# A change to a kernel

A Trainium2 kernel in raw Bass. Each change is traced through the code before it is run; then its result is given, and at the end why.

## The inputs

From the reference program:

~~~python
D_MODEL = 1024
BATCH = 1
SEQ = 512
DEPTH = 2
N_Q_HEADS = 8
N_KV_HEADS = 2
HEAD_DIM = 64
Q_GROUP = N_Q_HEADS // N_KV_HEADS
WINDOW = 128
BLOCK = 128
ROPE_THETA = 500000.0
ROT_DIM = HEAD_DIM // 4
ATTN_WIDTH = N_Q_HEADS * HEAD_DIM
KV_WIDTH = N_KV_HEADS * HEAD_DIM
NEG_INF = -1e30
CONV_WIDTH = D_MODEL // 2
CONV_K = 3
SSM_WIDTH = D_MODEL // 2
SSM_GROUP = 16
SSM_GROUPS = SSM_WIDTH // SSM_GROUP
SSM_STATE = 64
DT_MIN = 1e-3
DT_MAX = 1e-1
N_BRANCH = 3
GATE_WIDTH = N_BRANCH * D_MODEL
FFN_HIDDEN = -(-8 * D_MODEL // (3 * 256)) * 256
NORM_EPS = 1e-6
IN_SIZES = (ATTN_WIDTH, KV_WIDTH, KV_WIDTH, CONV_WIDTH, CONV_WIDTH, CONV_WIDTH, SSM_WIDTH, GATE_WIDTH)
IN_COLS = sum(IN_SIZES)
IN_SPLITS = tuple(int(v) for v in np.cumsum(IN_SIZES)[:-1])
DEPTH_2 = 1
ROPE_THETA_2 = 10000.0
EPS = 1e-6
ATTN_SCALE = HEAD_DIM ** -0.5
Q_BLOCK = 128
DSA_HEADS = 8
DSA_Q_RANK = 256
DSA_KV_RANK = 128
IDX_HEADS = 8
IDX_DIM = 64
DSA_TOPK_MAX = 256
NSA_HEADS = 8
CMP_BLOCK = 32
def setup_inputs(seed=0):
    out = dict(first_inputs(seed))
    for name, value in second_inputs(seed + 1).items():
        if name != "x":
            out[name + "_2"] = value
    return out
def setup_inputs(seed=0):
    import zlib
    import numpy as np
    out = dict(_drawn_inputs(seed))
    spreads = {}
    factors = {'b_gate': 5.421,
     'attn_sinks': 5.668,
     'ssm_a_re': 8.0,
     'ssm_b_re': 3.407,
     'ssm_b_im': 3.439,
     'ssm_c_re': 3.399,
     'ssm_c_im': 3.379,
     'ssm_log_dt': 2.7,
     'norm1_g_2': 3.794,
     'dsa_cq_g_2': 5.085,
     'dsa_ckv_g_2': 8.0,
     'idx_k_ln_g_2': 5.493,
     'idx_k_ln_b_2': 6.147,
     'dsa_qn_g_2': 8.0,
     'dsa_kn_g_2': 8.0,
     'nsa_cmp_pe_2': 8.0,
     'nsa_qn_g_2': 8.0,
     'nsa_kn_g_2': 8.0,
     'norm2_g_2': 8.0,
     'mem_norm_g_2': 8.0,
     'xq_norm_g_2': 8.0,
     'xk_norm_g_2': 8.0,
     'norm3_g_2': 9.64}
    for name, (base, spread) in spreads.items():
        noise = np.random.default_rng([zlib.crc32(name.encode()), seed]).standard_normal(out[name].shape)
        drawn = base * np.exp(spread * noise) if base else spread * noise
        out[name] = __import__('jax').numpy.asarray(drawn.astype(out[name].dtype))
    for name, factor in factors.items():
        out[name] = (out[name] * factor).astype(out[name].dtype)
    return out
~~~

## The kernel

This version passes the check below. Parts that the changes do not touch are left out, as marked.

~~~python
import math
from contextlib import ExitStack
import concourse.bass as bass
import numpy as np
from concourse import mybir
F32 = mybir.dt.float32
F32R = mybir.dt.float32r
ALU = mybir.AluOpType
ACT = mybir.ActivationFunctionType
AX_X = mybir.AxisListType.X
P = 128
SEQ = 512
NB = SEQ // P
# ... lines 14 to 16 left out
HEAD = 64
# ... lines 18 to 20 left out
FFN_CHUNKS = [(0, 8), (8, 8), (16, 6)]
# ... lines 22 to 29 left out
SSM_C = SEQ // SSM_T
SSM_G = P // SSM_H
SSM_GROUPS = 4 * SSM_G
SSM_BC = 4 * SSM_G * SSM_H
SSM_PARAMS = 3 * SSM_GROUPS + 4 * SSM_BC
CMP_N, CMP_L, CMP_STRIDE = 31, 32, 16
TOPK = 128
IDX_SCALE = 8 ** -0.5 * 64 ** -0.5
MEM = 256
UNITS_SW = 16
XHEADS = 4
RAW_SLOTS = 3
SPLIT_SLOTS = 3
GEMM_BANKS = 3
UNSCALED = 2
PROJECTIONS = [("p2", "cq0"), ("p2", "cq1"), ("p2", "ki"), ("p2", "ckv"), ("p2", "wg"),
# ... lines 46 to 56 left out
def mixer_plan(l):
    first = [("u", l, i) for i in range(4)] + [("q", l, 0), ("q", l, 1), ("v", l, 0), ("rot", l, 0), ("vt", l)]
# ... lines 59 to 65 left out
    for key in first:
        if key[0] not in ("rot", "vt"):
# ... lines 68 to 75 left out
    def step(unit):
        return [("unit", unit)] if unit <= UNITS_SW + 1 else []
    def scale(unit):
        return [("scale", unit)] if unit < UNITS_SW else []
    job = lambda kind, i: [("job", (kind, l, i))]
    for i in (2, 3):
        for kind in ("g1", "co"):
# ... lines 83 to 88 left out
    for n, (gate, out, i) in enumerate(pairs):
# ... lines 90 to 94 left out
        else:
            plan += job(out, i)
    plan += step(unit) + job("g0", 0) + step(unit + 1) + job("ao", 0)
    for i in range(1, KD):
        plan += job("g0", i) + job("ao", i)
# ... lines 100 to 112 stand in the diff
        for c, (t0, nt) in enumerate(FFN_CHUNKS):
            for t in range(t0, t0 + nt):
                jobs += [(("gt", l, t), 8, SEQ, "dve"), (("up", l, t), 8, SEQ, "dve")]
            jobs += [(("fo", l, c, i), nt, SEQ, "dve") for i in range(KD)]
    for key in PROJECTIONS:
        jobs += [(m, 8, MEM, "act") for m in MEMORY_AT.get(key, [])]
        K = {"kvd": 1, "kd": 1, "iq": 2, "uq": 2}.get(key[0], 8)
# ... lines 120 to 128 left out
    kind = key[0]
# ... lines 130 to 133 left out
    if kind in ("u", "k", "v", "cc", "cx", "cb"):
        return cols(w["w_in"][key[1]], W_IN_COLS[kind] + P * key[2])
    if kind in ("g0", "g1", "g2"):
# ... lines 137 to 149 left out
    if kind in ("gt", "up"):
# ... lines 151 to 177 left out
    if kind in ("xk", "xv", "xq", "xo"):
# ... lines 179 to 186 left out
    at, n = {}, 0
# ... lines 188 to 194 left out
        at[name] = (n, c)
# ... lines 196 to 198 left out
    at, n = param_columns()
    out = np.zeros((P, n), np.float32)
    def put(key, a):
        c, m = at[key]
        out[:, c:c + m] = a
# ... lines 204 to 235 left out
def pack_ssm(w):
    out = np.zeros((DEPTH, P, SSM_PARAMS), np.float32)
    for l in range(DEPTH):
        rdt = [w["ssm_a_re"][l].T, w["ssm_a_im"][l].T, np.broadcast_to(w["ssm_log_dt"][l], (SSM_STATE, SSM_GROUPS))]
        top, low = list(rdt), list(rdt)
        for ft in range(FEATURE_TILES):
            g = slice(ft * SSM_G, (ft + 1) * SSM_G)
            br, bi = (w[n][l, g].transpose(1, 0, 2).reshape(SSM_STATE, -1) for n in ("ssm_b_re", "ssm_b_im"))
            cr, ci = (w[n][l, g].transpose(2, 0, 1).reshape(SSM_STATE, -1) for n in ("ssm_c_re", "ssm_c_im"))
            top += [br, bi, cr, ci]
# ... lines 246 to 252 stand in the diff
                  ("cmp_add", NB * CMP_N), ("cmp_mul", NB * CMP_N)):
    CONST_AT[_name] = _n
    _n += _c
CONST_N = _n
def constants():
    c = np.zeros((P, CONST_N), np.float32)
    second = np.zeros((P, 2 * SEQ), np.float32)
    def put(name, a):
        a = np.asarray(a, np.float32).reshape(P, -1)
        c[:, CONST_AT[name]:CONST_AT[name] + a.shape[1]] = a
    put("ident", np.eye(P))
    put("ones", np.full((P, P), 1.0 / D_MODEL))
    put("blk", np.kron(np.eye(2), np.full((HEAD, HEAD), 1.0 / HEAD)))
    def rotation(half):
# ... lines 267 to 276 stand in the diff
        inv = np.float32(theta) ** (-np.arange(half, dtype=np.float32) / np.float32(half))
        if width == 16:
            inv = np.float32(theta) ** (-np.arange(0, 16, 2, dtype=np.float32) / np.float32(16))
        ang = (pos[:, None] * inv.astype(np.float32)[None, :]).astype(np.float32).astype(np.float64)
# ... lines 281 to 287 stand in the diff
    put("S1", b)
# ... lines 289 to 301 left out
def units_sw(l):
    out = []
    for b in range(NB):
        for j in range(4):
            out.append(dict(kind="sw", l=l, b=b, j=j, W=P if b == 0 else 2 * P, k0=0 if b == 0 else (b - 1) * P,
                            first=True, last=True))
# ... lines 308 to 313 left out
        out.append(dict(kind="slc", b=b, j=j, W=(b + 1) * P, k0=0, first=True, last=False))
        if j == 0:
            out.append(dict(kind="cmp", b=b, j=None, W=4 * CMP_N, k0=0, first=False, last=False))
        out.append(dict(kind="win", b=b, j=j, W=(b + 1) * P, k0=0, first=False, last=True))
# ... lines 318 to 322 left out
    for kind, make in (("nsa", units_nsa), ("dsa", units_dsa)):
# ... lines 324 to 337 left out
    def done(self, ins, sem=None):
        sem = sem or self.chain
# ... lines 340 to 342 left out
def block_program(nc, wstream, params, ssmp, cmpw, consts, rope2, xT, memT, outT):
    jobs = job_plan()
    weights = [j for j in jobs if j[1]]
    offset, number, taken = {}, {}, {}
    tile_of = {key: n for n, (key, *_) in enumerate(weights)}
    at = 0
    free_count = {"act": 0, "dve": 0}
    for n, (key, K, N, who) in enumerate(jobs):
# ... lines 351 to 358 left out
    with ctx:
        def sem(name):
            return ctx.enter_context(nc.semaphore(name))
        base = (nc.sbuf_base + 63) // 64 * 64
        cursor = [base]
        def place(name, shape, dt, at=None):
# ... lines 365 to 369 left out
        X, _ = place("x", [P, KD, SEQ], F32)
# ... lines 371 to 376 left out
        R, _ = place("work_m", [P, 2 * KD * SEQ], F32, at=m_at)
        R2, _ = place("work_b", [P, 24 * SEQ], F32, at=b_at)
        raw, _ = place("w_raw", [P, RAW_SLOTS, 8 * P], F32)
        Wh, _ = place("w_hi", [P, SPLIT_SLOTS, 8, P], F32R)
        Wl, _ = place("w_lo", [P, SPLIT_SLOTS, 8, P], F32R)
        CON, _ = place("consts", [P, CONST_N], F32)
        PAR, _ = place("params", [P, npar], F32)
# ... lines 384 to 387 left out
        tmp, _ = place("tmp", [P, 3, SEQ], F32)
        rawt, _ = place("raw_tile", [P, 2, SEQ], F32)
# ... lines 390 to 393 left out
        TS, _ = place("small_work", [P, 4448], F32)
        assert cursor[0] <= nc.sbuf_usable_end, (cursor[0], nc.sbuf_usable_end)
        psG = ctx.enter_context(nc.psum_tensor("psG", [P, GEMM_BANKS, SEQ], F32))
        psS = ctx.enter_context(nc.psum_tensor("psS", [P, 2, SEQ], F32))
        psT = ctx.enter_context(nc.psum_tensor("psT", [P, 2, SEQ], F32))
        psO = ctx.enter_context(nc.psum_tensor("psO", [P, SEQ], F32))
# ... lines 400 to 406 stand in the diff
            return PAR[:, c + i:c + i + n]
        eps, sgn, J = par("eps"), par("sgn"), par("J", 0, 9)
        s_raw = [sem(f"weights_landed{i}") for i in range(RAW_SLOTS)]
        s_hi = sem("weights_hi")
        s_split = sem("weights_split")
        s_job = sem("product_done")
        s_took = {"act": sem("product_taken_act"), "dve": sem("product_taken_dve")}
        s_mats = sem("matrices_landed")
        s_in, s_par, s_ssm0, s_rope2 = (sem(n + "_landed") for n in ("consts", "params", "ssm_eigen", "rope2"))
        s_x = [sem(f"x_landed{i}") for i in range(4)]
        s_mem = sem("memory_landed")
        s_ssmp = [sem("ssm_params_landed0"), sem("ssm_params_landed1")]
        s_toep, s_w2 = sem("toeplitz_landed"), sem("swapped_w_landed")
        s_cw = sem("cmp_weights_landed")
        s_out = sem("out_landed")
        c_act, c_dve, c_pool = sem("act_chain"), sem("dve_chain"), sem("pool_chain")
        s_sqk, s_sqm, s_ms, s_sd = sem("squares"), sem("squares_summed"), sem("mean_square"), sem("norm_root")
        s_dg, s_rr = sem("inverse_root_diagonal"), sem("inverse_root_spread")
        s_xs, s_hh, s_h, s_hp = sem("x_scaled"), sem("h_hi_ready"), sem("h_lo_ready_dve"), sem("h_lo_ready_pool")
        s_m, s_kx, s_kxsq, s_kxms, s_xtr, s_vx = (sem("mem_" + n) for n in (
            "h_ready", "keys_raw", "keys_squared", "keys_mean", "values_transposed", "values_ready"))
        s_xtr_in = sem("mem_values_raw")
        s_kxsd, s_kxn, s_norm = sem("mem_keys_root"), sem("mem_keys_ready"), sem("prob_factor")
        s_gh, s_gl, s_read = sem("raw_h_hi_ready"), sem("raw_h_lo_ready"), sem("raw_h_read")
        s_rs, s_xms, s_hsq = sem("inverse_root_copied"), sem("query_mean_scaled"), sem("hidden_hi_ready")
        s_sqk1, s_sqm1, s_var = sem("squares_scaled"), sem("squares_scaled_summed"), sem("norm1_variance")
        s_y, s_fin = sem("final_x_ready"), sem("final_norm")
# ... lines 434 to 440 stand in the diff
        s_silu, s_hid = sem("silu"), sem("hidden")
        s_sc, s_masked, s_neg, s_exp = sem("scores"), sem("masked"), sem("neg_max"), sem("exped")
        s_prob, s_cprob, s_tr, s_pt, s_pv, s_oe = (sem(x) for x in ("probs", "cmp_probs", "probs_t", "probs_t_sb", "pv", "attn_out"))
        s_is, s_ir, s_ia, s_sel = sem("idx_scores"), sem("idx_relu"), sem("idx_added"), sem("selected")
        s_p = {n: sem("post_" + n) for n in ("raw", "cmpin", "cmpo", "cmean", "cen", "sqa", "sqd", "mean", "sd",
# ... lines 446 to 455 left out
        qT1, kT1, vt1 = work(R, 0, [P, 4, SEQ]), work(R, 2048, [P, SEQ]), work(R, 2560, [P, NB, P])
# ... lines 457 to 474 left out
        half = [slice(SSM_C, 2 * SSM_C), slice(0, SSM_C)]
        Y2 = [R2[half[0], 11264:11776].rearrange("p (j x) -> p j x", x=P // 2),
              sqr[half[1], 1, :].rearrange("p (j x) -> p j x", x=P // 2)]
        GR = SSM_GROUPS
# ... lines 479 to 491 left out
        qn, qd, qi = (work(R, 2048 * i, [P, 4, SEQ]) for i in range(3))
# ... lines 493 to 508 left out
        qx, kx, vx = work(R2, 0, [P, 4, SEQ]), work(TS, 1100, [P, XHEADS, MEM]), work(TS, 2124, [P, 2, XHEADS * P])
# ... lines 510 to 532 left out
        def score_banks(u):
            if u["kind"] == "sw":
                return psS[:, :, 0:u["W"]]
            if u["kind"] == "x":
                return psS[:, u["n"] % 2, :].rearrange("p (a w) -> p a w", a=2)
            return psG[:, 0:2, 0:u["W"]] if u["n"] % 2 else psS[:, :, 0:u["W"]]
        def transpose_banks(u):
            n = u["n"]
# ... lines 541 to 546 stand in the diff
            kind = key[0]
            if kind == "glu":
# ... lines 549 to 598 left out
        def description(key):
            kind, name = key[0], key[1] if len(key) > 1 else None
            if kind == "p2":
                return {"kc": ("cmpk", ("nkn", 0), kc), "vc": ("cmpv", None, None), "cq0": ("lat", None, 0),
                        "cq1": ("lat2", None, 1), "ckv": ("lat1", None, 2), "wg": ("tokwg", None, None),
                        "vs": ("tok", None, vs), "vw": ("tok", None, vw), "ki": ("ln", None, ki),
                        "ks": ("rms", ("nkn", 1), ks), "kw": ("rms", ("nkn", 2), kw),
                        }.get(name) or ("qrms", ("nqn", 0), qn[:, int(name[2])], int(name[2]))
            return {"kvd": lambda: ("tokd", None, None), "kd": lambda: ("rms", ("dkn", 0), kd),
                    "iq": lambda: ("rope", None, qi[:, name]), "uq": lambda: ("qrms", ("dqn", 0), qd[:, name], 4 + name),
# ... lines 609 to 615 stand in the diff
            posts.append(dict(key=key, kind=kind, gain=gain, dest=dest, i=len(posts), tile=tile[0] if tile else None))
        by_key = {p["key"]: p for p in posts}
        block2_posts, x_posts = posts[:len(PROJECTIONS)], posts[len(PROJECTIONS):]
# ... lines 619 to 627 left out
        def step(p, *names_):
            for n_ in names_:
                tally[n_] += 1
                p[n_] = tally[n_]
# ... lines 632 to 635 left out
        for ps in (block2_posts, x_posts):
            for new, old in waves(ps):
# ... lines 638 to 642 left out
                for p, phase in old:
                    if phase in ("cmp", "cmean"):
                        step(p, "cmpo" if phase == "cmp" else "cmean", "cen")
                        if p["kind"] != "cmpv":
                            square_place(p)
                            step(p, "sqd")
                    elif phase == "mean":
# ... lines 650 to 657 stand in the diff
                    step(new, "cmpin")
        pairs = [(b, h) for b in reversed(range(1, NB)) for h in range(0, 8, 2)]
        steps = [(b, r) for b in reversed(range(1, NB)) for r in range(8, 8 + TOPK // 8)]
        pair_of, weighted_of, steps_of = {}, {}, {}
        done, chosen = [], 0
# ... lines 663 to 675 left out
                    pair_of[s_] = b, h
        assert len(done) == len(pairs) and len(steps) - chosen <= sum(len(units["nsa", b]) for b in range(NB))
# ... lines 678 to 683 stand in the diff
        def _(sp_eng):
            for i in range(4):
                sp_eng.dma_start(X[:, 2 * i:2 * i + 2, :], xT[:, 2 * i:2 * i + 2, :]).then_inc(s_x[i], 16)
            for n, (key, K, N, who) in enumerate(weights):
                if n >= RAW_SLOTS:
                    sp_eng.wait_ge(s_split, n - RAW_SLOTS + 1)
                src = wstream[offset[key]:offset[key] + K * P * P].rearrange("(p f) -> p f", p=P)
                sp_eng.dma_start(raw[:, n % RAW_SLOTS, 0:K * P], src).then_inc(s_raw[n % RAW_SLOTS], 16)
# ... lines 692 to 697 left out
        def _(pool):
            def split_weights(n):
                key, K, N, who = weights[n]
# ... lines 701 to 705 left out
                for at in range(0, K * P, piece):
                    c = slice(at, at + piece)
                    ins = pool.tensor_tensor(lo[:, c], w[:, c], hi[:, c].bitcast(F32), ALU.subtract)
# ... lines 709 to 713 left out
            def scale_probs(u):
                p, _ = probs(u)
                st = stats(u)
                pool.wait_ge(s_norm, u["v"] - units2[0]["v"] + 1)
                for a in range(2):
                    gate = 1.0
                    if u["kind"] != "dsa":
                        c = 3 * (u["j"] + 4 * a) + (1 if u["kind"] == "slc" else 2)
# ... lines 722 to 727 stand in the diff
                if n == tile_of["out2", 0] + SPLIT_SLOTS:
                    for u in units2:
                        if u["kind"] != "cmp":
# ... lines 731 to 734 left out
        def _(pe):
            def free_bank(key):
                n = number[key]
                if n >= GEMM_BANKS:
                    last = jobs[n - GEMM_BANKS][0]
                    who, count = taken[last]
                    pe.wait_ge(s_took[who], count)
                    if last[0] == "xq":
                        pe.wait_ge(s_xms, last[1] + 1)
                return psG[:, n % GEMM_BANKS, 0:jobs[n][2]]
            def product(key, between=None, reads=None):
                w = tile_of[key]
                K = weights[w][1]
                pe.wait_ge(s_split, w + 1)
                out = free_bank(key)
                for k in range(K):
                    if between and k in between:
                        square_mean(between[k])
                    hi, lo = moving(key, k)
                    for need in h_need(key, k):
                        pe.wait_ge(*need)
                    whi, wlo = Wh[:, w % SPLIT_SLOTS, k, :], Wl[:, w % SPLIT_SLOTS, k, :]
                    pe.matmul(out, whi, hi, start=(k == 0), stop=False)
                    pe.matmul(out, whi, lo, start=False, stop=False)
                    ins = pe.matmul(out, wlo, hi, start=False, stop=(k == K - 1))
                    if reads and k < K - 1:
                        ins.then_inc(s_read, 1)
                ins.then_inc(s_job, 1)
# ... lines 763 to 905 left out
            def unit_transpose(u):
# ... lines 907 to 921 left out
                for a in range(2):
                    for i, m in key_blocks(u):
                        ins = pe.transpose(out[0:m, a, i * P:(i + 1) * P], p[:, a, i * P:i * P + m], ident)
                ins.then_inc(s_tr, 1)
            def unit_pv(u):
                n, kind, b, j = u["n"], u["kind"], u["b"], u["j"]
# ... lines 928 to 941 stand in the diff
                if kind == "win":
# ... lines 943 to 967 left out
            def attention(us, side=None):
# ... lines 969 to 978 left out
                        unit_pv(us[i - 1])
# ... lines 980 to 1000 stand in the diff
                    if i:
                        unit_pv(us[i - 1])
                unit_pv(us[-1])
            def unit_step(l, i):
# ... lines 1005 to 1007 left out
                if 0 <= i < UNITS_SW:
# ... lines 1009 to 1018 stand in the diff
                for b in range(NB):
                    ins = pe.transpose(out[:, b * P:(b + 1) * P], tmp[:, 2, b * P:(b + 1) * P], ident)
                ins.then_inc(s_vt, 1)
            def phase_of(p, phase, heads_done=0):
                kind = p["kind"]
                N = CMP_N if kind == "cmpk" and phase != "cmp" else SEQ
                rt = cmpt[:, 0] if kind == "cmpk" else raws[p["i"] % 4][:, 0:N]
                sq = tmp[:, p.get("sq_at", 0), 0:N]
                if phase == "cmp":
# ... lines 1028 to 1032 left out
                    pe.wait_ge(s_vx, XHEADS)
# ... lines 1034 to 1040 left out
                elif phase == "cmean":
                    pe.wait_ge(s_p["raw"], p["raw"])
                    pe.wait_ge(s_kxsd, XHEADS)
                    pe.matmul(psT[:, 0, 0:N], blk, rt, start=True, stop=True).then_inc(s_p["cmean"], 1)
                elif phase == "mean":
# ... lines 1046 to 1049 left out
                    if p["sd"] > 1:
                        pe.wait_ge(s_p["sd"], p["sd"] - 1)
                    if kind == "lat2":
                        pe.matmul(psT[:, 1, 0:N], ones, tmp[:, posts[p["i"] - 1]["sq_at"], 0:N], start=True, stop=False)
                        pe.matmul(psT[:, 1, 0:N], ones, sq, start=False, stop=True).then_inc(s_p["mean"], 1)
                    else:
                        m = ones if kind == "lat1" else blk
# ... lines 1057 to 1081 stand in the diff
                    else:
                        pe.wait_ge(s_p["raw"], p["raw"])
# ... lines 1084 to 1137 left out
            for l in range(DEPTH):
                for what, key in mixer_plan(l):
# ... lines 1140 to 1144 left out
                    elif key == ("u", l, UNSCALED - 1):
                        product(key, reads=True)
                    elif what == "unit":
                        unit_step(l, key)
# ... lines 1149 to 1155 stand in the diff
                        product(key)
                for i in range(KD):
                    product(("mix", l, i))
# ... lines 1159 to 1189 left out
        def _(act):
# ... lines 1191 to 1198 left out
            def from_bank(key):
                n = number[key]
                act.wait_ge(s_job, tile_of[key] + 1)
                return psG[:, n % GEMM_BANKS, 0:jobs[n][2]]
            def round_weights(n):
                if n >= len(weights):
                    return
                K = weights[n][1]
# ... lines 1207 to 1382 left out
            def take(p):
                bank = from_bank(p["key"])
                rt = raws[p["i"] % 4]
                if p["i"] >= 4:
                    prev = posts[p["i"] - 4]
                    if prev["kind"] == "lat":
                        prev = posts[p["i"] - 3]
                    for n in (("cmpin",) if "cmpin" in prev else ("out", "toksb")):
# ... lines 1391 to 1400 stand in the diff
                    do(act.activation(tmp[:, p["sq_at"], :], bank, ACT.Square), s_took["act"])
                    act.sem_inc(s_p["sqa"], 1)
# ... lines 1403 to 1408 stand in the diff
                N = CMP_N if kind == "cmpk" else SEQ
                if phase == "mean":
                    act.wait_ge(s_p["mean"], p["mean"])
                    if p["sd"] > 2:
                        q = next(q for q in posts if q.get("sd") == p["sd"] - 2)
                        act.wait_ge(s_p["qn" if "qn" in q else "out"], q["qn" if "qn" in q else "out"])
                    scale = {"lat2": 4.0, "lat1": 8.0}.get(kind, 1.0)
                    do(act.activation(roots[p["sd"] % 2][:, 0:N], psT[:, 1, 0:N], ACT.Sqrt, bias=eps, scale=scale), s_p["sd"])
                elif phase == "query":
                    act.wait_ge(s_p["mean"], p["mean"])
                    if kind == "qrms":
                        src = psT[:, 1, 0:2 * NB].rearrange("p (b h) -> p b h", h=2)
                        do(act.activation(qs[:, p["tile"]], src, ACT.Sqrt, bias=eps), s_p["sd"])
                    else:
                        act.wait_ge(s_xms, p["tile"] + 1)
                        do(act.activation(xs[:, p["tile"]], xs[:, p["tile"]], ACT.Sqrt, bias=eps, scale=8.0), s_p["sd"])
                elif phase == "tok":
                    act.wait_ge(s_p["tok"], p["tok"])
                    t = psS[:, 0, :].rearrange("p (b c) -> p b c", c=P)
                    if kind == "tok":
                        do(act.activation(p["dest"], t, ACT.Copy), s_p["toksb"])
                    elif kind == "tokd":
                        do(act.activation(vd, t[:, :, HEAD:P], ACT.Copy), s_p["toksb"])
                    elif kind == "tokwg":
                        do(act.activation(wtok[:, :, :], t[:, :, 0:8], ACT.Copy, scale=IDX_SCALE))
                        do(act.activation(gtok[:, :, :], t[:, :, 104:128], ACT.Sigmoid), s_p["toksb"])
                    elif kind == "cmpv":
                        for i in range(4):
                            do(act.activation(vc[:, i], psS[:, 0, 0:P], ACT.Copy, scale=par("quad", i)),
                               s_p["toksb"] if i == 3 else None)
            def project(ps):
                for s_, (new, old) in enumerate(waves(ps)):
# ... lines 1441 to 1462 left out
                    if ps is block2_posts and s_ in pair_of:
                        b, h = pair_of[s_]
# ... lines 1465 to 1482 stand in the diff
            def memory_keys_take(j):
                bank = from_bank(("xk", j))
                do(act.activation(kx[:, j], bank, ACT.Copy), s_kx)
# ... lines 1486 to 1488 left out
                act.sem_inc(s_kxsq, 1)
# ... lines 1490 to 1493 left out
            def memory_values_take(j):
                bank = from_bank(("xv", j))
# ... lines 1496 to 1498 left out
                act.sem_inc(s_xtr_in, 1)
                round_after(("xv", j))
            def memory_values_copy(j):
                act.wait_ge(s_xtr, j + 1)
                src = psO[:, 0:MEM].rearrange("p (b c) -> p b c", c=P)
# ... lines 1504 to 1510 left out
            def take_mixer(key):
# ... lines 1512 to 1516 left out
                elif kind in ("q", "k"):
                    r = l * 5 + (key[2] if kind == "q" else 4)
                    bank = from_bank(key)
                    if r >= 2:
# ... lines 1521 to 1527 stand in the diff
                elif kind == "vt":
                    act.wait_ge(s_vt, l + 1)
                    bank = psG[:, number[key] % GEMM_BANKS, :]
                    do(act.activation(vt1[:, :, :].rearrange("p a b -> p (a b)"), bank, ACT.Copy), s_took["act"])
                    act.sem_inc(s_vtok, 1)
                elif kind == "cc":
                    bank = from_bank(key)
                    i = key[2]
                    act.wait_ge(*((s_cy, 4 * l + i) if i else (s_rope, 5 * (l + 1))))
                    do(act.activation(tmp[:, 0, :], bank, ACT.Copy), s_took["act"])
                elif kind == "glu":
                    bank = from_bank(key)
# ... lines 1540 to 1542 left out
                elif kind in ("g0", "g1", "g2"):
                    bank = from_bank(key)
# ... lines 1545 to 1550 left out
            for l in range(DEPTH):
# ... lines 1552 to 1570 left out
                else:
                    at = CONST_AT["C1"]
                    act.dma_start(CON[:, at:at + 2 * SEQ], consts[:, at:at + 2 * SEQ]).then_inc(s_in, 16)
# ... lines 1574 to 1621 left out
        def _(dve):
# ... lines 1623 to 1628 left out
            def tt(out, a, b, op, s=None):
                do(dve.tensor_tensor(out, a, b, op), s)
# ... lines 1631 to 1902 left out
            def unit_scale(u):
                n, kind, b, j = u["n"], u["kind"], u["b"], u["j"]
                st = stats(u)
# ... lines 1906 to 1926 left out
            def unit_out(u):
                if not u["last"]:
                    return
                kind, b, j = u["kind"], u["b"], u["j"]
# ... lines 1931 to 1937 stand in the diff
                    return
                hi, lo, t = {"sw": (Bh, Bl, j), "dsa": (Hh, Hl, j)}.get(kind, (Hh, Hl, 4 + j))
                do(dve.tensor_copy(hi[:, t, q], psO[:, 0:P]))
# ... lines 1941 to 1952 left out
            def take_mixer(key):
                kind, l = key[0], key[1]
                if kind == "u" and key[2] < UNSCALED:
                    tt(uT[:, key[2]], from_bank(key), rinv, ALU.mult, s_took["dve"])
                elif kind == "rot":
# ... lines 1958 to 1968 stand in the diff
                    tt(zc[:, 2:], from_bank(key), tmp[:, 0, :], ALU.mult, s_took["dve"])
                    y = tmp[:, 1, :]
# ... lines 1971 to 1978 left out
                elif kind == "glu":
                    i = key[2]
                    dve.wait_ge(s_took["act"], taken[key][1])
                    stt(tmp[:, 1, :], tmp[:, 0, :], 1.0, ysf[:, i], ALU.add, ALU.mult)
                    split(Bh[:, 8 + i], Bl[:, 8 + i], tmp[:, 1, :], v["glu_out"])
                elif kind in ("co", "so", "ao"):
# ... lines 1985 to 1987 left out
                    bank = from_bank(key)
                    dve.wait_ge(s_took["act"], taken[gate][1])
                    g = rawt[:, n % 2, :]
                    if kind == "co":
                        stt(partial[i], g, 1.0, bank, ALU.add, ALU.mult, s_took["dve"])
                        dve.sem_inc(s_sig, 1)
                    else:
                        stt(tmp[:, 0, :], g, 1.0, bank, ALU.add, ALU.mult, s_took["dve"])
                        dve.sem_inc(s_sig, 1)
                        dest = partial[i] if kind == "so" else tmp[:, 0, :]
# ... lines 1998 to 2018 left out
            def attention(us, side=None):
# ... lines 2020 to 2025 left out
                for i, u in enumerate(us):
# ... lines 2027 to 2032 left out
                    if side:
# ... lines 2034 to 2039 stand in the diff
                rt = cmpt[:, 0] if kind == "cmpk" else raws[p["i"] % 4]
                if phase in ("cmp", "cmean"):
# ... lines 2042 to 2049 left out
                    else:
                        dve.wait_ge(s_p["cmean"], p["cmean"])
                        tt(rt, rt, psT[:, 0, 0:N], ALU.subtract, s_p["cen"])
                    if kind != "cmpv":
                        if p["sq_wait"]:
                            dve.wait_ge(s_p["mean"], p["sq_wait"]["mean"])
                        tt(tmp[:, p["sq_at"], 0:N], rt, rt, ALU.mult, s_p["sqd"])
                elif phase == "mean":
                    r = roots[p["sd"] % 2][:, 0:N]
                    dve.wait_ge(s_p["sd"], p["sd"])
                    do(dve.reciprocal(r, r))
                    if kind in ("lat1", "lat2"):
                        tiles = [(0, posts[p["i"] - 1]), (1, p)] if kind == "lat2" else [(2, p)]
                        for n, (i, q) in enumerate(tiles):
                            gain = par("cq", i) if kind == "lat2" else par("ckv")
                            stt(tmp[:, 2, :], raws[q["i"] % 4], gain, r, ALU.mult, ALU.mult)
                            split(Bh[:, 8 + i], Bl[:, 8 + i], tmp[:, 2, :], s_p["out"] if n == len(tiles) - 1 else None)
# ... lines 2067 to 2076 stand in the diff
                        dve.wait_ge(s_p["mean"], p["mean"])
                        tt(pos, query_mean_bank(p)[:, 0:NB], root_sq[:, :], ALU.mult, s_xms)
                    dve.wait_ge(s_p["sd"], p["sd"])
                    do(dve.reciprocal(pos, pos))
                    if kind == "xqrms":
                        tt(pos, pos, root_tok[:, 0], ALU.mult)
# ... lines 2083 to 2092 stand in the diff
                        C, S = (a[:, CMP_L - 1::CMP_STRIDE] for a in (C, S))
                    dest = p["dest"]
                    dve.wait_ge(s_p["rot"], p["rot"])
# ... lines 2096 to 2098 left out
            def windows(p):
                i = 0 if p["kind"] == "cmpk" else 1
                dve.wait_ge(s_p["raw"], p["raw"])
                if i:
                    dve.wait_ge(s_p["cmpo"], i)
                for l0 in (0, CMP_STRIDE):
                    src = raws[p["i"] % 4][:, l0:l0 + CMP_STRIDE * CMP_N].rearrange("p (n l) -> p l n", l=CMP_STRIDE)
# ... lines 2106 to 2112 left out
            def project(ps):
                for s_, (new, old) in enumerate(waves(ps)):
# ... lines 2115 to 2123 left out
                        windows(new)
                    if ps is block2_posts:
# ... lines 2126 to 2144 stand in the diff
                unit_out(us[-1])
            dve.wait_ge(s_par, 16)
# ... lines 2147 to 2233 left out
    for key, K, _, _ in (job for job in job_plan() if job[1]):
# ... lines 2235 to 2253 left out
~~~

## The check

Each version is built for the chip and then run in the instruction-level simulator with its race detector on. The run must end, and the outputs must be finite and agree with the reference within bounds. A version can fail by a data race, a semaphore race, a deadlock, NaN or inf, wrong values, a read of memory that it has not written, or a refusal by the build. The simulator fills memory that was never written with NaN and refuses most reads of bytes that still belong to an earlier tile. The race detector takes semaphore waits and drains, with what follows from them, as order. Queue order serves between TensorE's matmuls and transposes, except in the row-tile case below; on another engine it does not order a compute instruction's write after an earlier compute instruction's read, whatever the distance. It also counts as data races, when nothing orders them, two engines on one PSUM bank and 32-partition quadrant, reads included; two matmuls from different row tiles of one tiling mode into one bank and quadrant; and two Pool instructions in which different Q7 cores both read or both write the same 16 partitions, the cores being counted from each operand's start partition. A wait on an engine's compute instruction covers its earlier compute instructions. Most reads of SBUF or PSUM bytes last written under another tensor's name are refused, padding included.

## Change 1, to the kernel above

~~~diff
--- before.py
+++ after.py
@@ -100,13 +100,13 @@
     assert t == SSM_LAST + 1 and unit + 1 >= UNITS_SW + 1
     return plan
 def job_plan():
-    shape = {"u": (8, "act"), "q": (8, "act"), "k": (8, "act"), "v": (8, "act"), "rot": (0, "dve"), "vt": (0, "act"),
+    shape = {"u": (8, "act"), "q": (8, "act"), "k": (8, "act"), "v": (8, "act"), "vt": (0, "act"),
              "cc": (8, "act"), "cx": (8, "dve"), "cb": (8, "dve"), "glu": (4, "act"), "g0": (8, "act"), "g1": (8, "act"),
              "g2": (8, "act"), "ao": (4, "dve"), "co": (4, "dve"), "so": (4, "dve")}
     jobs = []
     for l in range(DEPTH):
         for what, key in mixer_plan(l):
-            if what == "job":
+            if what == "job" and key[0] != "rot":
                 late = key[0] == "u" and key[2] < UNSCALED
                 jobs.append((key, shape[key[0]][0], SEQ, "dve" if late else shape[key[0]][1]))
         jobs += [(("mix", l, i), 8, SEQ, "dve") for i in range(KD)]
@@ -246,7 +246,7 @@
             low += [bi, br, ci, cr]
         out[l] = np.concatenate([np.concatenate(top, 1), np.concatenate(low, 1)])
     return out
-CONST_MATS = ("ident", "ones", "blk", "rot1", "rot2")
+CONST_MATS = ("ident", "ones", "blk", "rot2")
 CONST_AT = {n: i * P for i, n in enumerate(CONST_MATS)}
 MATS_N = _n = len(CONST_MATS) * P
 for _name, _c in (("C1", SEQ), ("S1", SEQ), ("sw", 2 * P), ("mk", SEQ),
@@ -267,10 +267,9 @@
         r = np.zeros((P, P))
         for base in (0, HEAD):
             for d in range(half):
-                r[base + d + half, base + d] = -1.0
+                r[base + d + half, base + d] = 1.0
                 r[base + d, base + d + half] = 1.0
         return r
-    put("rot1", rotation(8))
     put("rot2", rotation(32))
     def tables(theta, half, width):
         pos = np.arange(SEQ, dtype=np.float32)
@@ -281,7 +280,7 @@
         co, si = np.cos(ang).T, np.sin(ang).T
         ct, st = np.ones((HEAD, SEQ)), np.zeros((HEAD, SEQ))
         ct[:half], ct[half:2 * half] = co, co
-        st[:half], st[half:2 * half] = si, si
+        st[:half], st[half:2 * half] = -si, si
         return np.concatenate([ct, ct]), np.concatenate([st, st])
     a, b = tables(500000.0, 8, 16)
     put("C1", a)
@@ -400,7 +399,7 @@
         def con(name, n, rows=P):
             return CON[0:rows, CONST_AT[name]:CONST_AT[name] + n]
         ident, ones, blk = con("ident", P), con("ones", P), con("blk", P)
-        rots = {1: con("rot1", P), 2: con("rot2", P)}
+        halves_swapped = con("rot2", P)
         tabs = con("C1", SEQ), con("S1", SEQ)
         def par(key, i=0, n=1):
             c, _ = pcol[key]
@@ -434,7 +433,9 @@
         names = ("dt args coef wb w1 g_out g_sb wbt wt_sb u2 u2_sb ug ug_sb e z yc yc_sb yt ypre ys "
                  "ysplit glu_out toep_clear").split()
         v = {n: sem("ssm_" + n) for n in names}
-        s_rawt, s_rot, s_rope = sem("rope_in"), sem("rotated"), sem("roped")
+        s_rope, s_cleared = sem("roped"), sem("rope_out_cleared")
+        s_swap = [sem(f"halves_swapped{i}") for i in range(2)]
+        s_swap2 = [sem(f"halves_swapped_block2_{i}") for i in range(4)]
         s_vraw, s_vt, s_vtok = sem("v_raw"), sem("v_transposed"), sem("v_tok")
         s_cc, s_cy = sem("conv_cc"), sem("conv_y")
         s_sig, s_merged = sem("gate_sigmoid"), sem("merged")
@@ -541,6 +542,8 @@
             if narrow(u):
                 return psT[:, n % 2, :].rearrange("p (a w) -> p a w", a=2)
             return psT[:, :, :]
+        def x_out_bank(u):
+            return psG[:, number["xq", 1] % GEMM_BANKS, :] if u["n"] % 2 else psO
         def key_blocks(u):
             return [(i, P) for i in range(u["W"] // P)]
         def moving(key, k):
@@ -609,7 +612,7 @@
                     "xq": lambda: ("xqrms", ("xqn", 0), qx[:, name], name)}[kind]()
         PHASES = {"cmpk": ("", "", "cmp", "mean", "rot"), "cmpv": ("", "", "cmp", "tok"), "lat": ("",), "lat2": ("", "mean"),
                   "lat1": ("", "mean"), "tokwg": ("", "tok"), "tok": ("", "tok"), "tokd": ("", "tok"),
-                  "ln": ("", "cmean", "mean", "rot"), "rms": ("", "mean", "rot"), "rope": ("", "rot"), "qrms": ("", "query"), "xqrms": ("", "query")}
+                  "ln": ("", "cmean", "mean", "rot"), "rms": ("", "mean"), "rope": ("", "turn"), "qrms": ("", "query"), "xqrms": ("", "query")}
         posts = []
         for key in PROJECTIONS + [("xq", j) for j in range(4)]:
             kind, gain, dest, *tile = description(key)
@@ -650,8 +653,10 @@
                         step(p, "mean", "sd", "qn" if "rot" in PHASES[p["kind"]] else "out")
                     elif phase == "rot":
                         step(p, "rot", "rotd", "out")
+                    elif phase == "turn":
+                        step(p, "out")
                     elif phase == "query":
-                        step(p, "mean", "sd", *(("rot", "rotd") if p["kind"] == "qrms" else ()), "out")
+                        step(p, "mean", "sd", "out")
                     elif phase == "tok":
                         step(p, "tok", "toksb")
                 if new and new["kind"] in ("cmpk", "cmpv"):
@@ -678,6 +683,13 @@
         front_heads = 2 * len(pairs)
         def beside(i):
             return steps[chosen + i] if chosen + i < len(steps) else None
+        swaps = [0] * 4
+        for p in block2_posts:
+            if p["kind"] in ("rms", "rope", "qrms"):
+                swaps[p["i"] % 4] += 4 * 16
+                p["swapped"] = s_swap2[p["i"] % 4], swaps[p["i"] % 4]
+        def turned(dst, src, pieces):
+            return [(dst[h + to:h + to + n], src[h + at:h + at + n]) for h in (0, HEAD) for to, at, n in pieces]
         all_done = dict(tally)
         block2_done = {n_: max(p.get(n_, 0) for p in block2_posts) for n_ in s_p}
         @block.sync
@@ -722,6 +734,8 @@
                         gate = gtok[:, u["b"], c:c + 1]
                     ins = pool.tensor_scalar(p[:, a], p[:, a], st[:, 8 + a:9 + a], gate, ALU.mult, ALU.mult)
                     ins.then_inc(s_prob if a else c_pool, 1)
+            pool.memset(qT1, 0.0)
+            pool.memset(kT1, 0.0).then_inc(s_cleared, 1)
             for n in range(len(weights)):
                 if n in norm_before:
                     norm_low_parts(norm_before[n])
@@ -928,14 +942,16 @@
                 if kind == "cmp":
                     return
                 pe.wait_ge(s_pt, n + 1)
-                if u["first"] and u["group"]:
+                if kind == "x":
+                    pe.wait_ge(s_oe, u["group"] - 1)
+                elif u["first"] and u["group"]:
                     pe.wait_ge(s_oe, u["group"])
                 _, t = probs(u)
                 blocks = key_blocks(u)
                 if kind == "x":
                     for a in range(2):
                         for i, m in blocks:
-                            ins = pe.matmul(psO[:, a * P:(a + 1) * P], vx[:, i, (2 * j + a) * P:(2 * j + a + 1) * P],
+                            ins = pe.matmul(x_out_bank(u)[:, a * P:(a + 1) * P], vx[:, i, (2 * j + a) * P:(2 * j + a + 1) * P],
                                             t[0:m, a, i, :], start=(i == 0), stop=(i == blocks[-1][0]))
                     ins.then_inc(s_pv, 1)
                     return
@@ -980,21 +996,17 @@
                 unit_pv(us[-1])
             def memory_attention(us):
                 product(("xq", 0), between={5: "norm2"})
-                product(("xq", 1))
-                for j in range(2):
-                    phase_of(x_posts[j], "query")
+                for j in range(1, XHEADS):
+                    product(("xq", j))
+                    phase_of(x_posts[j - 1], "query")
                 pe.wait_ge(s_kxn, XHEADS)
-                pe.wait_ge(s_p["out"], x_posts[1]["out"])
+                pe.wait_ge(s_p["raw"], x_posts[1]["raw"])
                 unit_scores(us[0])
                 unit_scores(us[1])
-                product(("xq", 2))
-                phase_of(x_posts[2], "query")
+                phase_of(x_posts[3], "query")
                 for i, u in enumerate(us):
-                    if i == 1:
-                        product(("xq", 3))
-                        phase_of(x_posts[3], "query")
                     if i == 2:
-                        pe.wait_ge(s_p["out"], all_done["out"])
+                        pe.wait_ge(s_p["raw"], x_posts[3]["raw"])
                     if i + 2 < len(us):
                         unit_scores(us[i + 2])
                     unit_transpose(u)
@@ -1009,10 +1021,6 @@
                     unit_transpose(us[i])
                 if 1 <= i <= UNITS_SW:
                     unit_pv(us[i - 1])
-            def rotate(key):
-                r = key[1] * 5 + key[2]
-                pe.wait_ge(s_rawt, r + 1)
-                pe.matmul(free_bank(key), rots[1], rawt[:, r % 2, :], start=True, stop=True).then_inc(s_rot, 1)
             def values_to_partitions(l):
                 out = free_bank(("vt", l))
                 pe.wait_ge(s_vraw, l + 1)
@@ -1057,25 +1065,17 @@
                         pe.matmul(psT[:, 1, 0:N], m, sq, start=True, stop=True).then_inc(s_p["mean"], 1)
                 elif phase == "query":
                     pe.wait_ge(s_p["sqa"], p["sqa"])
-                    if p["sd"] > 1:
+                    if p["sd"] > 1 and kind == "qrms":
                         pe.wait_ge(s_p["sd"], p["sd"] - 1)
                     w, m = (2, blk[:, 0::HEAD]) if kind == "qrms" else (1, ones[:, 0:1])
                     for b in range(NB):
                         ins = pe.matmul(query_mean_bank(p)[:, b * w:(b + 1) * w], sq[:, b * P:(b + 1) * P], m, start=True, stop=True)
                     ins.then_inc(s_p["mean"], 1)
-                    if kind == "qrms":
-                        pe.wait_ge(s_p["raw"], p["raw"])
-                        if p["rotd"] > 1:
-                            pe.wait_ge(s_p["rotd"], p["rotd"] - 1)
-                        pe.matmul(psS[:, 1, 0:N], rots[2], rt, start=True, stop=True).then_inc(s_p["rot"], 1)
                 elif phase == "rot":
-                    if "qn" in p:
-                        pe.wait_ge(s_p["qn"], p["qn"])
-                    else:
-                        pe.wait_ge(s_p["raw"], p["raw"])
+                    pe.wait_ge(s_p["qn"], p["qn"])
                     if p["rotd"] > 1:
                         pe.wait_ge(s_p["rotd"], p["rotd"] - 1)
-                    pe.matmul(psS[:, 1, 0:N], rots[2], rt, start=True, stop=True).then_inc(s_p["rot"], 1)
+                    pe.matmul(psS[:, 1, 0:N], halves_swapped, rt, start=True, stop=True).then_inc(s_p["rot"], 1)
                 elif phase == "tok":
                     if kind == "cmpv":
                         pe.wait_ge(s_p["cen"], p["cen"])
@@ -1149,7 +1149,7 @@
                     elif what == "scale":
                         pass
                     elif key[0] == "rot":
-                        rotate(key)
+                        pass
                     elif key[0] == "vt":
                         values_to_partitions(l)
                     else:
@@ -1391,10 +1391,10 @@
                         if n in prev:
                             act.wait_ge(s_p[n], prev[n])
                 if "sqa" in p:
-                    if p["tile"] is None:
+                    if p["gain"] is None or p["kind"] == "lat":
                         do(act.activation(rt, bank, ACT.Copy), s_p["raw"])
                     else:
-                        do(act.activation(rt if p["kind"] == "qrms" else p["dest"], bank, ACT.Copy,
+                        do(act.activation(p["dest"] if p["kind"] == "xqrms" else rt, bank, ACT.Copy,
                                           scale=par(*p["gain"])), s_p["raw"])
                     if p["sq_wait"]:
                         act.wait_ge(s_p["mean"], p["sq_wait"]["mean"])
@@ -1403,6 +1403,9 @@
                 else:
                     do(act.activation(rt, bank, ACT.Copy), s_took["act"])
                     act.sem_inc(s_p["raw"], 1)
+                if "swapped" in p:
+                    for dst, src in turned(p["dest"], rt, ((0, 32, 32), (32, 0, 32))):
+                        act.dma_start(dst, src).then_inc(p["swapped"][0], 16)
                 round_after(p["key"])
             def phase_of(p, phase):
                 kind = p["kind"]
@@ -1465,18 +1468,14 @@
                         indexer_head(b, h, psT[:, 0])
                         indexer_head(b, h + 1, psO)
             def memory_attention(us):
-                for j in range(2):
+                take(x_posts[0])
+                for j in range(1, XHEADS):
                     take(x_posts[j])
-                for j in range(2):
-                    phase_of(x_posts[j], "query")
+                    phase_of(x_posts[j - 1], "query")
+                phase_of(x_posts[3], "query")
                 unit_exp(us[0])
                 unit_exp(us[1])
-                take(x_posts[2])
-                phase_of(x_posts[2], "query")
                 for i, u in enumerate(us):
-                    if i == 1:
-                        take(x_posts[3])
-                        phase_of(x_posts[3], "query")
                     unit_copy(u)
                     if i + 2 < len(us):
                         unit_exp(us[i + 2])
@@ -1521,7 +1520,11 @@
                         act.wait_ge(s_rope, r - 1)
                     do(act.activation(rawt[:, r % 2, :], bank, ACT.Copy, scale=HEAD ** -0.5 if kind == "q" else 1.0),
                        s_took["act"])
-                    act.sem_inc(s_rawt, 1)
+                    dest = qT1[:, key[2]] if kind == "q" else kT1
+                    if r == 0:
+                        act.wait_ge(s_cleared, 1)
+                    for dst, src in turned(dest, rawt[:, r % 2, :], ((0, 8, 8), (8, 0, 8))):
+                        act.dma_start(dst, src).then_inc(s_swap[r % 2], 16)
                 elif kind == "v":
                     do(act.activation(tmp[:, 2, :], from_bank(key), ACT.Copy), s_took["act"])
                     act.sem_inc(s_vraw, 1)
@@ -1931,7 +1934,7 @@
                 dve.wait_ge(s_pv, u["v"] + 1)
                 q = slice(b * P, (b + 1) * P)
                 if kind == "x":
-                    o = psO[:, 0:2 * P].rearrange("p (a q) -> p a q", a=2)
+                    o = x_out_bank(u)[:, 0:2 * P].rearrange("p (a q) -> p a q", a=2)
                     two = slice(2 * j, 2 * j + 2)
                     do(dve.tensor_copy(Mh[:, two, q], o))
                     tt(Ml[:, two, q], o, Mh[:, two, q].bitcast(F32), ALU.subtract, s_oe)
@@ -1958,11 +1961,11 @@
                     i = key[2]
                     r = l * 5 + i
                     dve.wait_ge(s_in, 16 * (l + 1))
-                    dve.wait_ge(s_rot, r + 1)
+                    dve.wait_ge(s_swap[r % 2], 4 * 16 * (r // 2 + 1))
                     dest = qT1[:, i] if i < 4 else kT1
-                    tt(tmp[:, 0, :], psG[:, number[key] % GEMM_BANKS, :], tabs[1], ALU.mult, s_took["dve"])
+                    tt(dest, dest, tabs[1], ALU.mult)
                     tt(tmp[:, 1, :], rawt[:, r % 2, :], tabs[0], ALU.mult)
-                    tt(dest, tmp[:, 0, :], tmp[:, 1, :], ALU.add, s_rope)
+                    tt(dest, dest, tmp[:, 1, :], ALU.add, s_rope)
                 elif kind == "cx":
                     i = key[2]
                     dve.wait_ge(s_took["act"], taken["cc", l, i][1])
@@ -2034,6 +2037,13 @@
                         side(i)
                 unit_out(us[-2])
                 unit_out(us[-1])
+            def turn(p, rt, done=None):
+                C, S = tabs
+                dve.wait_ge(s_p["raw"], p["raw"])
+                tt(tmp[:, 2, :], rt, C, ALU.mult)
+                dve.wait_ge(*p["swapped"])
+                tt(p["dest"], p["dest"], S, ALU.mult)
+                tt(p["dest"], p["dest"], tmp[:, 2, :], ALU.add, done)
             def phase_of(p, phase):
                 kind = p["kind"]
                 N = CMP_N if kind == "cmpk" else SEQ
@@ -2067,10 +2077,12 @@
                     elif kind == "ln":
                         tt(rt, rt, r, ALU.mult)
                         ts(rt, rt, par("lng"), par("lnb"), ALU.mult, ALU.add, s_p["qn"])
+                    elif kind == "rms":
+                        turn(p, rt)
+                        tt(p["dest"], p["dest"], r, ALU.mult, s_p["out"])
                     else:
                         stt(rt, rt, par(*p["gain"]), r, ALU.mult, ALU.mult, s_p["qn"])
                 elif phase == "query":
-                    C, S = tabs
                     pos, neg, scale = ((qs[:, p["tile"]], qneg[:, p["tile"]], HEAD ** -0.5) if kind == "qrms" else
                                        (xs[:, p["tile"]], xneg[:, p["tile"]], P ** -0.5))
                     if kind == "xqrms":
@@ -2083,10 +2095,9 @@
                     ts(neg, pos, -scale, None, ALU.mult)
                     ts(pos, pos, scale, None, ALU.mult, None, None if kind == "qrms" else s_p["out"])
                     if kind == "qrms":
-                        dve.wait_ge(s_p["rot"], p["rot"])
-                        tt(tmp[:, 2, :], psS[:, 1, :], S, ALU.mult, s_p["rotd"])
-                        tt(p["dest"], rt, C, ALU.mult)
-                        tt(p["dest"], p["dest"], tmp[:, 2, :], ALU.add, s_p["out"])
+                        turn(p, rt, s_p["out"])
+                elif phase == "turn":
+                    turn(p, rt, s_p["out"])
                 elif phase == "rot":
                     C, S = tabs
                     if kind == "cmpk":
@@ -2126,19 +2137,17 @@
                         for b, r in steps_of.get(s_, []):
                             indexer_step(b, r)
             def memory_attention(us):
-                for j in range(2):
+                for j in range(3):
                     phase_of(x_posts[j], "query")
                 unit_max(us[0])
                 unit_max(us[1])
+                phase_of(x_posts[3], "query")
                 unit_scale(us[0])
-                phase_of(x_posts[2], "query")
                 for i, u in enumerate(us):
                     if i + 2 < len(us):
                         unit_max(us[i + 2])
                     if i + 1 < len(us):
                         unit_scale(us[i + 1])
-                    if i == 0:
-                        phase_of(x_posts[3], "query")
                     if i >= 2:
                         unit_out(us[i - 2])
                 unit_out(us[-2])
~~~

### Trace

**1. The hunks in order.**
- `job_plan`: the `rot` jobs leave the psG numbering.
- Constants: `rot1` goes, `rot2` becomes an unsigned swap, and the S tables carry the sign.
- Semaphores: `s_rawt` and `s_rot` go; `s_cleared`, `s_swap[2]` and `s_swap2[4]` arrive.
- `x_out_bank`: odd memory units output to the psG bank of `("xq", 1)`, even ones to psO.
- `PHASES` and `step`: `rms` loses `rot`, `rope` gets `turn`, and `qrms` loses its `rot` and `rotd` counts.
- - `swaps` and `turned`: semaphore totals and slice pairs for the half-swapping copies.
- Pool: one memset each of qT1 and kT1, then `s_cleared`.
- PE: output bank and waits of the x units, the new order of `memory_attention`, and no rotation matmul for q/k or rms/rope/qrms.
- ACT: gain on the raw copy, four DMAs per tile into `p["dest"]`, qT1 or kT1, and a new memory order.
- DVE: in-place products on `dest`, `turn`, and a new memory order.

**2. Rotation arithmetic.** Formerly `r[base + d + half, base + d] = -1.0` gave output d the value -x[d+half], multiplied by +sin. Now the swap gives x[d+half] and `st[:half]` is -si. Output d+half gets x[d] and +si. The values agree for the 8-row and the 32-row case, and for `halves_swapped` with phase `rot`.

**3. Does each DMA read finished data?** `do(act.activation(rawt[:, r % 2, :], ...), s_took["act"])` precedes `act.dma_start(dst, src)` on the same queue. Queue order alone would not suffice. The body of `done` is partly left out, but the code puts bare `act.sem_inc(s_p["raw"], 1)` after `do`, which signals completion only if `do` waits. On that reading the source is complete.

**4. `s_swap` counts.** Each tile issues two heads times two pieces, four DMAs, so 64. DVE waits `4 * 16 * (r // 2 + 1)`: r=0 gives 64 on slot 0, r=1 gives 64 on slot 1, r=4 gives 192 on slot 0 (r=0, 2, 4), r=5 gives 192 on slot 1 (1, 3, 5), r=9 gives 320 on slot 1. All are full totals. Could r+2 fill the count of r? ACT waits `s_rope` >= r-1 before tile r, so the add of r-2 has finished, and its DMA wait came earlier. The same wait frees `rawt[:, r % 2]`. This holds.

**5. Which rows of qT1 does the DMA write?** In the mixer, `turned(dest, ..., ((0, 8, 8), (8, 0, 8)))` writes partitions 0-15 and 64-79 only. DVE then runs `tt(dest, dest, tabs[1], ALU.mult)` over all 128 partitions. Partitions 16-63 and 80-127 are read from whatever lies there and multiplied by a zero of S1.

**6. Layer 0.** `pool.memset(qT1, 0.0)` and `pool.memset(kT1, 0.0).then_inc(s_cleared, 1)` precede the weight loop, and ACT waits for `s_cleared` at `r == 0`. DVE reaches it through the DMA semaphore. Rows 16-63 are zeros written under R, the tensor that `work(R, 0, ...)` views. Clean on the visible lines.

**7. Layer 1.** The memsets stand outside any loop over layers, so they run once. Who writes those bytes between? qT1 covers R columns 0-2047 and kT1 2048-2559. R is `place("work_m", [P, 2 * KD * SEQ], F32, at=m_at)`: 8192 columns laid over another placed tensor. That size is exactly two [P, 8, SEQ] tensors, a hi and a lo. The F32R pair `Mh`, `Ml` (see `Mh[:, two, q].bitcast(F32)`) fits the place. The declaration (lines 371-376) is left out, as is the merge split after `dest = partial[i] if kind == "so" else tmp[:, 0, :]`.

**8. Is Mh written in layer 0?** `product(("mix", l, i))` runs with K=8 after every layer's mixer and needs the merged eight hi and eight lo tiles, signalled by `s_merged`. Those are what `work_m` is named for. With tile i at column 512·i, tiles 0-4 of the hi part cover qT1 and kT1. They are written once the window units finish, across all 128 partitions, under another name than `work_m`.

**9. The meeting.** For l=1, i=0, r=5, four DMAs rewrite partitions 0-15 and 64-79 of qT1[0] under R. The DVE product then reads partitions 16-63 and 80-127, last written in layer 0 under another name than `work_m`. The numbers are finite and zero times them is zero, so hardware would give the right values. But the check refuses this read of bytes last written under another tensor's name, whatever factor follows. Formerly `dest` was first fully written by the add, with no read of it before. The added in-place read is the new exposure, and `if r == 0` confirms there is no second clearing.

**10. Block 2 `turn`.** The pieces `((0, 32, 32), (32, 0, 32))` in both heads cover all 128 partitions, so no stale row is read. `swaps[i % 4] += 64` gives totals per raw slot. `take` reuses a slot only after the `out` of post i-4. For rms, gain comes before the swap and `r` is applied after; the head mean is the same for both halves, so the values agree. The `qn`/`out` choice in `step` matches the ACT wait.

**11. Memory units.** Scores need `qx` raw only, since the norm goes through the later scale; `raw` of post 1, then of post 3 before unit 4, covers them. PV waits `s_oe` >= group-1, right for two alternating output banks. The xq1 bank is first overwritten after ACT passed its `s_xms` waits, reached by `s_pt`. After the last unit, the next product (number of xq3 plus 1) falls on the xq1 bank, and `free_bank` waits only for xq1's taking. Whether `h_need` waits for unit 7's `unit_out`, which reads that bank, is in left-out lines. This stays a possible race, later in time.

**12. Weighing.** The counts, signs and swap DMAs hold. The stale-name read in layer 1 needs no particular schedule, depends only on the overlay at `m_at`, and is met before block 2's open question. The forecast is a refused read at the first layer-1 product `tt(dest, dest, tabs[1], ALU.mult)`. The residual doubt is the unprinted placement.

Verdict before the run: it reads memory that it has not written, or goes out of bounds (chance of passing: 22 in 100).

### Result

The version read memory that it had not written, or went out of bounds.

~~~text
RuntimeError: Attempt to read data for sbuf tensor work_m_56 (id: 13) accessed memory that's potentially conflicting with
  - m_hi_52 (line 368, 
~~~

## Trying a fix

Step 9 found it: the reading tensor is `work_m_56` (id 13), the conflicting one `m_hi_52`, step 7's overlay; the message is cut after "line 368". With partial swap DMAs, row-limited reads at `rot` avoid the stale rows. The one-time clearing only served the full read, so it goes too.

~~~diff
--- before.py
+++ after.py
@@ -434,5 +434,5 @@
                  "ysplit glu_out toep_clear").split()
         v = {n: sem("ssm_" + n) for n in names}
-        s_rope, s_cleared = sem("roped"), sem("rope_out_cleared")
+        s_rope = sem("roped")
         s_swap = [sem(f"halves_swapped{i}") for i in range(2)]
         s_swap2 = [sem(f"halves_swapped_block2_{i}") for i in range(4)]
@@ -735,6 +735,4 @@
                     ins = pool.tensor_scalar(p[:, a], p[:, a], st[:, 8 + a:9 + a], gate, ALU.mult, ALU.mult)
                     ins.then_inc(s_prob if a else c_pool, 1)
-            pool.memset(qT1, 0.0)
-            pool.memset(kT1, 0.0).then_inc(s_cleared, 1)
             for n in range(len(weights)):
                 if n in norm_before:
@@ -1522,6 +1520,4 @@
                        s_took["act"])
                     dest = qT1[:, key[2]] if kind == "q" else kT1
-                    if r == 0:
-                        act.wait_ge(s_cleared, 1)
                     for dst, src in turned(dest, rawt[:, r % 2, :], ((0, 8, 8), (8, 0, 8))):
                         act.dma_start(dst, src).then_inc(s_swap[r % 2], 16)
@@ -1964,7 +1960,9 @@
                     dve.wait_ge(s_swap[r % 2], 4 * 16 * (r // 2 + 1))
                     dest = qT1[:, i] if i < 4 else kT1
-                    tt(dest, dest, tabs[1], ALU.mult)
-                    tt(tmp[:, 1, :], rawt[:, r % 2, :], tabs[0], ALU.mult)
-                    tt(dest, dest, tmp[:, 1, :], ALU.add, s_rope)
+                    for h in (0, HEAD):
+                        tt(tmp[h:h + 16, 1, :], dest[h:h + 16], tabs[1][h:h + 16], ALU.mult)
+                    tt(dest, rawt[:, r % 2, :], tabs[0], ALU.mult)
+                    for h in (0, HEAD):
+                        tt(dest[h:h + 16], dest[h:h + 16], tmp[h:h + 16, 1, :], ALU.add, s_rope if h else None)
                 elif kind == "cx":
                     i = key[2]
~~~

Only partitions 0-15 and 64-79, which the four DMAs wrote, are read before the full product with `tabs[0]` writes every row, in both layers. `s_rope` still rises once per tile, on the last add, and the row slices start in equal quadrants. Open risks are the earlier DMA write into `work_m`, whose other views are left out, and the bank of `("xq", 1)`, which the first product after the memory units may overwrite while the last `unit_out` reads it. Chance of passing: 62 in 100.

The patched version passed the check.

The run confirms that limiting the read to the swapped rows suffices without clearing, in the simulator (the patched version was not run on a chip). The patch cures the fault; it gives up both memsets and `s_cleared`, for two more DVE instructions per tile. The forecast calls the other views of `work_m` left out, but `qn, qd, qi = (work(R, 2048 * i, [P, 4, SEQ]) for i in range(3))` is printed. No hunk ran alone.

## Why change 1 failed

The rule, from the check, is that most reads of bytes last written under another tensor's name are refused, and this product's read is one of them, whatever factor follows. Before the change the closing add wrote every row of `dest`, and no product read it first. The message names no instruction. The patch that passed alters only the clearing and the arithmetic on `dest` at `rot`, and in layer 0 the memsets had written the other rows under `work_m`, so the refused read is that of the layer-1 product.

By the code's arithmetic the chip would multiply finite stale values by zero and add the right term, so only the checker objects (not run).

The trace in hindsight. The forecast was right. Steps 5, 7 and 9 decided it. Step 10 is too broad: "reuses a slot only after the `out` of post i-4". `take` waits for `cmpin` or `toksb` on other kinds, and moves to post i-3 after a `lat`; for the swapped kinds `out` holds. Steps 7 and 8 inferred the `m_at` overlay, and step 3 the body of `done`, both in lines that are left out; the message confirms the overlay. Step 11 says that `free_bank` waits only for the taking of xq1; the printed code also waits for `s_xms` after an `xq` job, though neither wait covers unit 7's output. The code behind step 11's possible race on the bank of `("xq", 1)` is unchanged in the patched version, where the detector reported no race; which wait orders the two accesses is in lines that are left out.

To carry over. When an output buffer becomes an in-place input filled only on some partitions, check in every layer who last wrote the other partitions and under which name, even where the factor is zero; a clearing outside the layer loop serves only until an overlaid tensor is written.
